# A change to a kernel

A Trainium2 kernel in Tile. Each change is traced through the code before it is run; then its result is given, and at the end why.

## The inputs

From the reference program:

~~~python
D_MODEL = 1024
BATCH = 1
SEQ = 1024
DEPTH = 1
SSM_D_INNER = D_MODEL
SSM_HEAD_DIM = 64
SSM_HEADS = SSM_D_INNER // SSM_HEAD_DIM
SSM_GROUPS = 4
SSM_STATE = 128
SSM_CONV = 4
SSM_CHUNK = 128
SSM_CONV_DIM = SSM_D_INNER + 2 * SSM_GROUPS * SSM_STATE
ATT_D = D_MODEL
ATT_HEAD_DIM = 64
ATT_HEADS = ATT_D // ATT_HEAD_DIM
ATT_BLOCK = 128
RMS_EPS = 1e-6
IN_SPLITS = (SSM_D_INNER, SSM_CONV_DIM, SSM_HEADS, ATT_D, ATT_D, ATT_D, ATT_HEADS, ATT_D, D_MODEL, D_MODEL)
IN_COLS = SSM_D_INNER + SSM_CONV_DIM + SSM_HEADS + 4 * ATT_D + ATT_HEADS + 2 * D_MODEL
kernel_name = 'hybrid_ssd_fox_gated_merge'
_drawn_inputs = setup_inputs
def setup_inputs(seed: int = 0) -> dict:
    key = jax.random.key(seed)
    ks = jax.random.split(key, 16)
    f32 = jnp.float32
    nl = DEPTH
    nrm = jax.random.normal
    x = nrm(ks[0], (BATCH, SEQ, D_MODEL), f32)
    pre_norm_g = 1.0 + 0.05 * nrm(ks[1], (nl, D_MODEL), f32)
    w_in = nrm(ks[2], (nl, D_MODEL, IN_COLS), f32) * D_MODEL ** -0.5
    conv_w = nrm(ks[3], (nl, SSM_CONV, SSM_CONV_DIM), f32) * SSM_CONV ** -0.5
    conv_b = 0.02 * nrm(ks[4], (nl, SSM_CONV_DIM), f32)
    dt0 = jnp.exp(jax.random.uniform(ks[5], (nl, SSM_HEADS), f32, minval=math.log(1e-3), maxval=math.log(1e-1)))
    dt_bias = dt0 + jnp.log(-jnp.expm1(-dt0))
    a_log = jnp.log(jax.random.uniform(ks[6], (nl, SSM_HEADS), f32, minval=1.0, maxval=16.0))
    d_skip = 1.0 + 0.1 * nrm(ks[7], (nl, SSM_HEADS), f32)
    ssm_norm_g = 1.0 + 0.05 * nrm(ks[8], (nl, SSM_D_INNER), f32)
    fgate_b = jax.random.uniform(ks[9], (nl, ATT_HEADS), f32, minval=1.0, maxval=4.0)
    w_branch_ssm = nrm(ks[10], (nl, SSM_D_INNER, D_MODEL), f32) * SSM_D_INNER ** -0.5
    w_branch_att = nrm(ks[11], (nl, ATT_D, D_MODEL), f32) * ATT_D ** -0.5
    w_out = nrm(ks[12], (nl, D_MODEL, D_MODEL), f32) * D_MODEL ** -0.5
    post_norm_g = 1.0 + 0.05 * nrm(ks[13], (nl, D_MODEL), f32)
    return {'x': x, 'pre_norm_g': pre_norm_g, 'w_in': w_in, 'conv_w': conv_w, 'conv_b': conv_b,
            'dt_bias': dt_bias, 'a_log': a_log, 'd_skip': d_skip, 'ssm_norm_g': ssm_norm_g,
            'fgate_b': fgate_b, 'w_branch_ssm': w_branch_ssm, 'w_branch_att': w_branch_att,
            'w_out': w_out, 'post_norm_g': post_norm_g}
def setup_inputs(seed=0):
    import zlib
    import numpy as np
    out = dict(_drawn_inputs(seed))
    spreads = {}
    factors = {'conv_b': 2.977}
    for name, (base, spread) in spreads.items():
        noise = np.random.default_rng([zlib.crc32(name.encode()), seed]).standard_normal(out[name].shape)
        drawn = base * np.exp(spread * noise) if base else spread * noise
        out[name] = __import__('jax').numpy.asarray(drawn.astype(out[name].dtype))
    for name, factor in factors.items():
        out[name] = (out[name] * factor).astype(out[name].dtype)
    return out
~~~

## The kernel

This version passes the check below.

~~~python
import itertools
from contextlib import ExitStack
import concourse.bass as bass
from concourse import mybir
from concourse._compat import with_exitstack
from concourse.masks import make_identity
F32 = mybir.dt.float32
F32R = mybir.dt.float32r
BF16 = mybir.dt.bfloat16
AF = mybir.ActivationFunctionType
ALU = mybir.AluOpType
AX = mybir.AxisListType
PSUM = bass.MemoryType.PSUM
P = 128
T = 1024
D = 1024
NK = D // P
NT = T // P
HALF = 512
NG = 4
HEADS = 16
EPS = 1e-6
NEG = -1.0e30
EARLY_S = 4
EARLY_A = 8
EARLY_GA = {0: (0,), 2: (1,), 4: (2,), 6: (3,), 7: (4, 5), 8: (6, 7)}
OFF_Z, OFF_X, OFF_DT = 0, 1024, 3072
OFF_B, OFF_C = 2048, 2560
OFF_Q, OFF_K, OFF_V, OFF_F = 3088, 4112, 5136, 6160
OFF_ZA, OFF_GS, OFF_GA = 6176, 7200, 8224
def _unit_columns():
    cols = {}
    for i in range(8):
        cols["z", i] = OFF_Z + P * i
        cols["x", i] = OFF_X + P * i
        cols["q", i] = OFF_Q + P * i
        cols["k", i] = OFF_K + P * i
        cols["za", i] = OFF_ZA + P * i
        cols["gs", i] = OFF_GS + P * i
        cols["ga", i] = OFF_GA + P * i
    for g in range(NG):
        cols["b", g] = OFF_B + P * g
        cols["c", g] = OFF_C + P * g
    return cols
_COLS = _unit_columns()
_UNIT = {key: i for i, key in enumerate(_COLS)}
def _interleave(main, main_cost, fill, fill_cost):
    done = [0.0, 0.0]
    gens = [main, fill]
    cost = [main_cost, max(fill_cost, 1e-9)]
    live = [True, True]
    while any(live):
        w = 0 if done[0] / cost[0] <= done[1] / cost[1] else 1
        if not live[w]:
            w = 1 - w
        try:
            done[w] += next(gens[w])
        except StopIteration:
            live[w] = False
            done[w] = 1e9
def _chain(*gens):
    for g in gens:
        yield from g
def _run(gen):
    for _ in gen:
        pass
@with_exitstack
def hybrid_layer(ctx: ExitStack, tc, a, out, dbg=None):
    nc = tc.nc
    dbg = dbg or {}
    const = ctx.enter_context(tc.tile_pool(name="const", bufs=1))
    big = ctx.enter_context(tc.tile_pool(name="big", bufs=1))
    pmm = ctx.enter_context(tc.tile_pool(name="pmm", bufs=2, space=PSUM))
    wp = ctx.enter_context(tc.tile_pool(name="wp", bufs=2))
    gp = ctx.enter_context(tc.tile_pool(name="gp", bufs=2))
    ident = const.tile([P, P], F32, name="ident")
    make_identity(nc, ident)
    identb = const.tile([P, P], BF16, name="identb")
    nc.vector.tensor_copy(identb, ident)
    onesr = const.tile([P, P], F32R, name="onesr")
    ones = onesr.bitcast(F32)
    nc.vector.memset(ones, 1.0)
    tri = const.tile([P, P], F32, name="tri")
    nc.gpsimd.affine_select(tri, ones, [[1, P]], ALU.is_ge, 0.0, base=0, channel_multiplier=-1)
    stri = const.tile([P, P], F32, name="stri")
    nc.gpsimd.affine_select(stri, ones, [[-1, P]], ALU.is_gt, 0.0, base=0, channel_multiplier=1)
    strir = const.tile([P, P], F32R, name="strir")
    nc.vector.tensor_copy(strir, stri)
    maskb = const.tile([P, P], BF16, name="maskb")
    mtmp = gp.tile([P, P], F32, tag="th", name="mtmp")
    nc.vector.tensor_scalar(mtmp, stri, 0.0, None, ALU.mult)
    nc.gpsimd.affine_select(mtmp, mtmp, [[-1, P]], ALU.is_ge, NEG, base=0, channel_multiplier=1)
    nc.vector.tensor_copy(maskb, mtmp)
    cst = const.tile([P, 128], F32, name="cst")
    nc.scalar.dma_start(cst, a["cst"])
    cw = cst[:, 0:64].rearrange("p (i j) -> p i j", j=4)
    cb = cst[:, 64:80]
    preg = cst[:, 80:88]
    ng = cst[:, 88:96]
    dsk = cst[:, 96:104]
    alog = cst[:, 104:120]
    bdf = cst[0:32, 120:121]
    epst = const.tile([P, 1], F32, name="epst")
    nc.vector.memset(epst, EPS)
    warm = const.tile([P, 1], F32, name="warm")
    nc.scalar.activation(warm, epst, AF.Sqrt)
    eps4 = const.tile([P, 1], F32, name="eps4")
    nc.vector.memset(eps4, 4.0 * EPS)
    nc.vector.tensor_scalar(cst[:, 0:80], cst[:, 0:80], 0.5, None, ALU.mult)
    f_dram = tc.dram_tile([HEADS, 2, T], F32, name="f_dram")
    ms_dram = tc.dram_tile([NK, P, T], F32, name="ms_dram")
    th_dram = tc.dram_tile([EARLY_S + EARLY_A, P, T], F32, name="th_dram")
    def load_split(src, shape):
        raw = wp.tile(shape, F32, tag="raw", name="raw")
        nc.sync.dma_start(raw, src)
        wh = wp.tile(shape, F32R, tag="wh", bufs=3, name="wh")
        nc.scalar.activation(wh, raw, AF.Copy)
        wl = wp.tile(shape, F32R, tag="wl", bufs=3, name="wl")
        nc.vector.tensor_tensor(wl, raw, wh, ALU.subtract)
        return wh, wl
    hh = big.tile([P, NK, T], F32R, tag="bigh", name="hh")
    hl = big.tile([P, NK, T], F32R, tag="bigl", name="hl")
    hhs = [hh[:, k, :] for k in range(NK)]
    hls = [hl[:, k, :] for k in range(NK)]
    def half(ch):
        return slice(ch * HALF, (ch + 1) * HALF)
    def product(src, xh, xl, evac, order=(0, 1), tiles={}):
        wh, wl = load_split(src, [P, NK, P])
        for ch in order:
            sl = half(ch)
            if ch in tiles:
                ps = tiles[ch]()
            else:
                ps = pmm.tile([P, HALF], F32, tag="mm", name="ps_in")
            for k in range(NK):
                nc.tensor.matmul(ps, wh[:, k, :], xh[k][:, sl], start=(k == 0), stop=False)
                nc.tensor.matmul(ps, wh[:, k, :], xl[k][:, sl], start=False, stop=False)
                nc.tensor.matmul(ps, wl[:, k, :], xh[k][:, sl], start=False, stop=(k == NK - 1))
            evac(ch, sl, ps)
            yield 5.2
    def project(key, evac, order=(0, 1), tiles={}):
        return product(a["wu"][_UNIT[key]], hhs, hls, evac, order, tiles)
    def early_gate(key, i):
        def evac(ch, sl, ps):
            th = gp.tile([P, HALF], F32, tag="th", name="th")
            nc.scalar.activation(th, ps, AF.Tanh, scale=0.5)
            nc.gpsimd.dma_start(th_dram[i, :, sl], th)
        return project(key, evac)
    def split_and_gate(src, pool, name, base, early):
        yh = [pool.tile([P, T], F32R, name=f"yh{i}") for i in range(NK)]
        yl = [pool.tile([P, T], F32R, name=f"yl{i}") for i in range(NK)]
        def split(i):
            nc.scalar.activation(yh[i], src[:, i, :], AF.Copy)
            nc.vector.tensor_tensor(yl[i], src[:, i, :], yh[i], ALU.subtract)
        for i in range(early, NK):
            split(i)
            def evac(ch, sl, ps, i=i):
                nc.scalar.activation(src[:, i, sl], ps, AF.Tanh, scale=0.5)
            _run(project((name, i), evac))
        for i in range(early):
            split(i)
            nc.gpsimd.dma_start(src[:, i, :], th_dram[base + i])
        return yh, yl
    def gate(ps):
        th = gp.tile([P, HALF], F32, tag="th", name="th")
        nc.scalar.activation(th, ps, AF.Tanh, scale=0.5)
        nc.vector.scalar_tensor_tensor(th, th, 1.0, ps, ALU.add, ALU.mult)
        return th
    dtn = const.tile([P, NT, 32], F32, name="dtn")
    da = const.tile([P, NT, HEADS], F32, name="da")
    dah = const.tile([P, NT, HEADS], F32R, name="dah")
    dal = const.tile([P, NT, HEADS], F32R, name="dal")
    tend = const.tile([P, NT, HEADS], F32, name="tend")
    cdec = const.tile([P, NT, HEADS], F32, name="cdec")
    with tc.tile_pool(name="pro", bufs=1, reuse_waits="tile") as pro, tc.tile_pool(
        name="prop", bufs=4, space=PSUM, reuse_waits="tile"
    ) as prop:
        ss = pro.tile([P, NT], F32, name="ss")
        rstd = pro.tile([P, NT], F32, name="rstd")
        for hf in range(2):
            xs_ = []
            for j in range(4):
                t = hf * 4 + j
                xt = pro.tile([P, D], F32, tag="xt", bufs=8, name="xt")
                nc.sync.dma_start(xt, a["x"][t * P : (t + 1) * P, :])
                sqt = pro.tile([P, D], F32, tag="sqt", bufs=1, name="sqt")
                nc.scalar.activation(sqt, xt, AF.Square, accum_out=ss[:, t : t + 1])
                nc.scalar.activation(rstd[:, t : t + 1], ss[:, t : t + 1], AF.Sqrt, bias=epst, scale=1.0 / D)
                nc.vector.reciprocal(rstd[:, t : t + 1], rstd[:, t : t + 1])
                nc.vector.tensor_scalar(xt, xt, rstd[:, t : t + 1], None, ALU.mult)
                xs_.append(xt)
            sl = half(hf)
            for k in range(NK):
                pt = prop.tile([P, HALF], F32, tag="pt", name="pt")
                for j in range(4):
                    nc.tensor.transpose(pt[:, j * P : (j + 1) * P], xs_[j][:, k * P : (k + 1) * P], ident)
                g = preg[:, k : k + 1]
                if k % 4 == 3:
                    nc.vector.tensor_scalar(hh[:, k, sl], pt, g, None, ALU.mult)
                else:
                    nc.scalar.activation(hh[:, k, sl], pt, AF.Copy, scale=g)
                nc.vector.scalar_tensor_tensor(
                    hl[:, k, sl], pt, g, hh[:, k, sl], ALU.mult, ALU.subtract
                )
    def dt_and_f(pp):
        scr = big.tile([P, NK, T], F32, tag="m", name="scr")
        dft = scr[0:32, 0, :]
        fc = scr[0:HEADS, 1, :]
        fr = scr[0:HEADS, 2:4, :]
        wdf = scr[:, 4, 0:256].rearrange("p (k c) -> p k c", k=NK)
        lo = scr[0:32, 4, 512:1024]
        u, zz, z2 = (scr[:, 5, 256 * n : 256 * n + 256].rearrange("p (c h) -> p c h", c=NT) for n in range(3))
        w_ea = scr[:, 6, 0 : 256 + HEADS]
        w = w_ea[:, 0:256].rearrange("p (c h) -> p c h", c=NT)
        ea = w_ea[:, 256:]
        nc.sync.dma_start(wdf, a["wdf"])
        nc.vector.tensor_scalar(ea, alog, -1.0, None, ALU.mult)
        dl = wp.tile([P, NK, P], F32R, tag="wh", bufs=3, name="dl")
        nc.vector.memset(dl[:, :, 64:128].bitcast(F32), 0.0)
        nc.vector.tensor_copy(dl[:, :, 0:32], wdf)
        nc.vector.tensor_tensor(dl[:, :, 32:64], wdf, dl[:, :, 0:32], ALU.subtract)
        for ch in range(2):
            sl = half(ch)
            ps = pmm.tile([P, HALF], F32, tag="mm", name="ps_df")
            for k in range(NK):
                nc.tensor.matmul(ps, dl[:, k, :], hh[:, k, sl], start=(k == 0), stop=False)
                nc.tensor.matmul(ps, dl[:, k, :], hl[:, k, sl], start=False, stop=(k == NK - 1))
            nc.scalar.activation(lo, ps[32:64, :], AF.Identity, bias=bdf)
            nc.vector.tensor_tensor(dft[:, sl], ps[0:32, :], lo, ALU.add)
        pt = pp.tile([P, HALF], F32, tag="tr", bufs=2, name="pt_df")
        for c in range(NT):
            nc.tensor.transpose(pt[:, c * 32 : (c + 1) * 32], dft[:, c * P : (c + 1) * P], ident[0:32, 0:32])
        nc.vector.tensor_copy(u, pt[:, 0 : NT * 32].rearrange("p (c h) -> p c h", c=NT))
        nc.vector.scalar_tensor_tensor(w, u, -1.0, u, ALU.mult, ALU.max)
        nc.scalar.activation(w_ea, w_ea, AF.Exp, scale=-1.0)
        nc.vector.tensor_scalar(zz, w, 2.0, None, ALU.add)
        nc.vector.reciprocal(zz, zz)
        nc.vector.tensor_tensor(zz, zz, w, ALU.mult)
        nc.vector.tensor_tensor(z2, zz, zz, ALU.mult)
        nc.vector.tensor_scalar(w, z2, 1.0 / 17.0, 1.0 / 15.0, ALU.mult, ALU.add)
        for n in (13, 11, 9, 7, 5, 3, 1):
            nc.vector.tensor_tensor(w, w, z2, ALU.mult)
            nc.vector.tensor_scalar(w, w, 1.0 / n, None, ALU.add)
        nc.vector.tensor_tensor(w, w, zz, ALU.mult)
        nc.vector.tensor_scalar(z2[:, :, 0:16], u[:, :, 0:16], 0.0, None, ALU.max)
        nc.vector.tensor_scalar(z2[:, :, 16:32], u[:, :, 16:32], 0.0, None, ALU.min)
        nc.vector.scalar_tensor_tensor(
            dtn[:, :, 0:16], w[:, :, 0:16], 2.0, z2[:, :, 0:16], ALU.mult, ALU.add
        )
        nc.vector.scalar_tensor_tensor(
            dtn[:, :, 16:32], w[:, :, 16:32], -2.0, z2[:, :, 16:32], ALU.mult, ALU.add
        )
        nc.vector.scalar_tensor_tensor(
            da, dtn[:, :, 0:16], -1.0, ea.unsqueeze(1).to_broadcast([P, NT, HEADS]), ALU.mult, ALU.mult
        )
        nc.vector.tensor_copy(dah, da)
        nc.vector.tensor_tensor(dal, da, dah, ALU.subtract)
        pe_ = pp.tile([P, HALF], F32, tag="tr", bufs=2, name="pt_te")
        nc.tensor.matmul(pe_[:, 0:P], stri, da.rearrange("p c h -> p (c h)"), start=True, stop=True)
        nc.tensor.matmul(pe_[:, P : 2 * P], ones, da.rearrange("p c h -> p (c h)"), start=True, stop=True)
        nc.scalar.activation(tend, pe_[:, 0:P].rearrange("p (c h) -> p c h", c=NT), AF.Exp)
        nc.scalar.activation(cdec, pe_[:, P : 2 * P].rearrange("p (c h) -> p c h", c=NT), AF.Exp)
        for ch in range(2):
            pf = pp.tile([P, HALF], F32, tag="tr", bufs=2, name="pt_f")
            for j in range(4):
                c = ch * 4 + j
                nc.tensor.matmul(
                    pf[0:HEADS, j * P : (j + 1) * P], dtn[:, c, 16:32], tri, start=True, stop=True
                )
            for j in range(4):
                c = ch * 4 + j
                if c == 0:
                    nc.vector.tensor_copy(fc[:, 0:P], pf[0:HEADS, 0:P])
                else:
                    nc.vector.tensor_scalar(
                        fc[:, c * P : (c + 1) * P], pf[0:HEADS, j * P : (j + 1) * P],
                        fc[:, c * P - 1 : c * P], None, ALU.add,
                    )
        nc.vector.tensor_scalar(fr[:, 0, :].bitcast(F32R), fc, -1.0, None, ALU.mult)
        nc.vector.scalar_tensor_tensor(
            fr[:, 1, :].bitcast(F32R), fc, -1.0, fr[:, 0, :], ALU.mult, ALU.subtract
        )
        nc.sync.dma_start(f_dram, fr)
        if "dtn" in dbg:
            nc.sync.dma_start(dbg["dtn"], dtn)
            nc.sync.dma_start(dbg["fc"], fc)
    with tc.tile_pool(name="ssm", bufs=1, reuse_waits="tile") as sp, tc.tile_pool(
        name="ssmp", bufs=1, space=PSUM, reuse_waits="tile"
    ) as pp:
        def conv_unit(key, tile_idx, dst):
            before = [None]
            def evac(ch, sl, ps):
                up = sp.tile([P, HALF + 4], F32, tag="u", bufs=2, name="up")
                if ch == 0:
                    nc.vector.memset(up[:, 0:3], 0.0)
                else:
                    nc.vector.tensor_copy(up[:, 0:3], before[0][:, HALF : HALF + 3])
                before[0] = up
                nc.scalar.activation(up[:, 3 : HALF + 3], ps, AF.Copy)
                d = dst[:, sl]
                nc.vector.tensor_scalar(
                    d, up[:, 3 : HALF + 3], cw[:, tile_idx, 3:4], cb[:, tile_idx : tile_idx + 1], ALU.mult, ALU.add
                )
                for j in (2, 1, 0):
                    nc.vector.scalar_tensor_tensor(
                        d, up[:, j : j + HALF], cw[:, tile_idx, j : j + 1], d, ALU.mult, ALU.add
                    )
                th = gp.tile([P, HALF], F32, tag="th", name="th")
                nc.scalar.activation(th, d, AF.Tanh)
                nc.vector.scalar_tensor_tensor(d, th, 1.0, d, ALU.add, ALU.mult)
            return project(key, evac)
        groups = {}
        def xbc(g):
            xs = [sp.tile([P, T], F32, tag="xs", bufs=4, name=f"xs{j}") for j in range(2)]
            bt = sp.tile([P, T], F32, tag="bt", bufs=2, name="bt")
            ct = sp.tile([P, T], F32, tag="ct", bufs=2, name="ct")
            groups[g] = (xs, bt, ct)
            yield from conv_unit(("b", g), 8 + g, bt)
            yield from conv_unit(("c", g), 12 + g, ct)
            for j in range(2):
                yield from conv_unit(("x", 2 * g + j), 2 * g + j, xs[j])
        def ssd(g):
            xs, bt, ct = groups[g]
            hs = slice(4 * g, 4 * g + 4)
            prev = None
            yps = None
            for c in range(NT):
                cs = slice(c * P, (c + 1) * P)
                rh = sp.tile([P, 4, P], F32R, tag="rh", bufs=2, name="rh")
                rl = sp.tile([P, 4, P], F32R, tag="rl", bufs=2, name="rl")
                tri4 = tri.unsqueeze(1).to_broadcast([P, 4, P])
                nc.gpsimd.tensor_tensor(rh, tri4, dah[:, c, hs].unsqueeze(2).to_broadcast([P, 4, P]), ALU.mult)
                nc.gpsimd.tensor_tensor(rl, tri4, dal[:, c, hs].unsqueeze(2).to_broadcast([P, 4, P]), ALU.mult)
                tr = pp.tile([P, HALF], F32, tag="tr", bufs=2, name="tr")
                nc.tensor.transpose(tr[:, 0:P], xs[0][:, cs], ident)
                nc.tensor.transpose(tr[:, P : 2 * P], xs[1][:, cs], ident)
                xdt = sp.tile([P, 4, 64], F32, tag="xdt", bufs=2, name="xdt")
                nc.vector.tensor_tensor(
                    xdt, tr[:, 0 : 2 * P].rearrange("p (h d) -> p h d", h=4),
                    dtn[:, c, hs].unsqueeze(2).to_broadcast([P, 4, 64]), ALU.mult,
                )
                nc.tensor.matmul(tr[:, 3 * P :], bt[:, cs], ct[:, cs], start=True, stop=True)
                cbm = sp.tile([P, P], F32, tag="cbm", bufs=2, name="cbm")
                nc.vector.tensor_tensor(cbm, tr[:, 3 * P :], tri, ALU.mult)
                seg = pp.tile([P, 4, P], F32, tag="sg", bufs=2, name="seg")
                nc.tensor.matmul(seg, strir, rh, start=True, stop=False)
                nc.tensor.matmul(seg, strir, rl, start=False, stop=True)
                m4 = sp.tile([P, 4, P], F32, tag="m4", bufs=2, name="m4")
                nc.scalar.activation(m4, seg, AF.Exp)
                nc.vector.tensor_tensor(m4, m4, cbm.unsqueeze(1).to_broadcast([P, 4, P]), ALU.mult)
                if c > 0:
                    eps_ = pp.tile([P, 4, P], F32, tag="sg", bufs=2, name="eps_")
                    nc.tensor.matmul(eps_, onesr, rh, start=True, stop=False)
                    nc.tensor.matmul(eps_, onesr, rl, start=False, stop=True)
                    ce = sp.tile([P, 4, P], F32, tag="ce", bufs=2, name="ce")
                    nc.scalar.activation(ce, eps_, AF.Exp)
                    nc.gpsimd.tensor_tensor(ce, ce, ct[:, cs].unsqueeze(1).to_broadcast([P, 4, P]), ALU.mult)
                if c < NT - 1:
                    nc.tensor.transpose(tr[:, 2 * P : 3 * P], bt[:, cs], ident)
                    bn = sp.tile([P, P], F32, tag="bn", bufs=2, name="bn")
                    nc.scalar.activation(bn, tr[:, 2 * P : 3 * P], AF.Copy)
                    xe = sp.tile([P, 4, 64], F32, tag="xe", bufs=2, name="xe")
                    nc.gpsimd.tensor_tensor(
                        xe, xdt, tend[:, c, hs].unsqueeze(2).to_broadcast([P, 4, 64]), ALU.mult
                    )
                    st = pp.tile([P, 4, 64], F32, tag="st", bufs=1, name="st")
                    nc.tensor.matmul(st, bn, xe, start=True, stop=True)
                    new = sp.tile([P, 4, 64], F32, tag="prev", bufs=3, name="new")
                    if c == 0:
                        nc.vector.tensor_copy(new, st)
                    else:
                        nc.gpsimd.tensor_tensor(
                            new, prev, cdec[:, c, hs].unsqueeze(2).to_broadcast([P, 4, 64]), ALU.mult
                        )
                        nc.vector.tensor_tensor(new, new, st, ALU.add)
                if c % 2 == 0:
                    yps = pp.tile([P, 2, 2 * P], F32, tag="y", bufs=1, name="yps")
                cc = slice((c % 2) * P, (c % 2 + 1) * P)
                for j in range(2):
                    for e in range(2):
                        h = 2 * j + e
                        nc.tensor.matmul(
                            yps[e * 64 : e * 64 + 64, j, cc], xdt[:, h, :], m4[:, h, :], start=True, stop=(c == 0)
                        )
                    if c > 0:
                        for e in range(2):
                            h = 2 * j + e
                            nc.tensor.matmul(
                                yps[e * 64 : e * 64 + 64, j, cc], prev[:, h, :], ce[:, h, :], start=False, stop=True
                            )
                if c < NT - 1:
                    prev = new
                if c % 2 == 1:
                    c2 = slice((c - 1) * P, (c + 1) * P)
                    for j in range(2):
                        i = 2 * g + j
                        nc.vector.scalar_tensor_tensor(
                            xs[j][:, c2], xs[j][:, c2], dsk[:, i : i + 1], yps[:, j, :], ALU.mult, ALU.add
                        )
                yield 3.5
        def z_gate(g):
            xs = groups[g][0]
            for j in range(2):
                def evac(ch, sl, ps, j=j):
                    th = gate(ps)
                    nc.vector.tensor_tensor(xs[j][:, sl], xs[j][:, sl], th, ALU.mult)
                yield from project(("z", 2 * g + j), evac)
        def ssm_norm(g):
            xs = groups[g][0]
            for ch in range(2):
                sl = half(ch)
                s0 = sp.tile([P, HALF], F32, tag="s0", name="s0")
                s1 = sp.tile([P, HALF], F32, tag="s1", name="s1")
                nc.scalar.activation(s0, xs[0][:, sl], AF.Square)
                nc.scalar.activation(s1, xs[1][:, sl], AF.Square)
                nc.gpsimd.tensor_tensor(s0, s0, s1, ALU.add)
                pv = pp.tile([P, HALF], F32, tag="tr", bufs=2, name="pv")
                nc.tensor.matmul(pv, ones, s0, start=True, stop=True)
                nc.scalar.activation(s1, pv, AF.Sqrt, bias=eps4, scale=1.0 / 256.0)
                nc.vector.reciprocal(s1, s1)
                for j in range(2):
                    i = 2 * g + j
                    nc.vector.scalar_tensor_tensor(
                        ys[:, i, sl], xs[j][:, sl], ng[:, i : i + 1], s1, ALU.mult, ALU.mult
                    )
                yield 1.0
        dt_and_f(pp)
        ys = big.tile([P, NK, T], F32, tag="m", name="ys")
        _run(xbc(0))
        for g in range(NG):
            fill, cost = [], 0.0
            if g > 0:
                fill += [z_gate(g - 1), ssm_norm(g - 1)]
                cost += 22.8
            if g < NG - 1:
                fill.append(xbc(g + 1))
                cost += 41.6
            else:
                fill += [early_gate(("gs", i), i) for i in range(2)]
                cost += 20.8
            _interleave(ssd(g), 28.0, _chain(*fill), cost)
        _run(z_gate(NG - 1))
        _run(ssm_norm(NG - 1))
        for i in range(2, EARLY_S):
            _run(early_gate(("gs", i), i))
        if "yssm" in dbg:
            for i in range(NK):
                nc.sync.dma_start(dbg["yssm"][i], ys[:, i, :])
    with tc.tile_pool(name="bra", bufs=1, reuse_waits="tile") as bp:
        yh, yl = split_and_gate(ys, bp, "gs", 0, EARLY_S)
        for i in range(NK):
            def evac(ch, sl, ps, i=i):
                nc.vector.scalar_tensor_tensor(ys[:, i, sl], ys[:, i, sl], 1.0, ps, ALU.add, ALU.mult)
                nc.gpsimd.dma_start(ms_dram[i, :, sl], ys[:, i, sl])
            _run(product(a["wbs"][i], yh, yl, evac))
    ya = big.tile([P, NK, T], F32, tag="m", name="ya")
    with tc.tile_pool(name="att", bufs=1, reuse_waits="tile") as ap, tc.tile_pool(
        name="attp", bufs=1, space=PSUM, reuse_waits="tile"
    ) as pp:
        qa = [ap.tile([P, T], F32R, name=f"qa{e}") for e in range(2)]
        ka = [ap.tile([P, T], F32R, name=f"ka{e}") for e in range(2)]
        qb = [ap.tile([P, T], F32R, name=f"qb{e}") for e in range(2)]
        kb = [ap.tile([P, T], F32R, name=f"kb{e}") for e in range(2)]
        nc.vector.memset(qb[1][0:64, :].bitcast(F32), 0.0)
        nc.vector.memset(kb[1][0:64, :].bitcast(F32), 0.0)
        nc.vector.memset(qb[0][64:66, :].bitcast(F32), 1.0)
        nc.vector.memset(qb[1][0:2, :].bitcast(F32), 1.0)
        vs = {}
        def att_v(quad):
            for j in range(2):
                vs[2 * quad + j] = ap.tile([P, NT, P], F32, tag="v", bufs=3, name=f"v{j}")
            ws = [load_split(a["wv"][quad, j], [P, 4, 2 * P]) for j in range(2)]
            for t2 in range(NT // 2):
                ps = pmm.tile([P, 2, 2 * P], F32, tag="mm", name="ps_v")
                for j in range(2):
                    t = 2 * t2 + j
                    tsl = slice(t * P, (t + 1) * P)
                    for k in range(NK):
                        wh, wl = ws[k // 4]
                        nc.tensor.matmul(ps[:, j, :], hh[:, k, tsl], wh[:, k % 4, :], start=(k == 0), stop=False)
                        nc.tensor.matmul(ps[:, j, :], hh[:, k, tsl], wl[:, k % 4, :], start=False, stop=False)
                        nc.tensor.matmul(
                            ps[:, j, :], hl[:, k, tsl], wh[:, k % 4, :], start=False, stop=(k == NK - 1)
                        )
                for j in range(2):
                    nc.scalar.activation(
                        vs[2 * quad + j][:, 2 * t2 : 2 * t2 + 2, :], ps[:, :, j * P : (j + 1) * P], AF.Copy
                    )
                yield 5.2
        def att_qk(hp):
            def evac_q(ch, sl, ps):
                for e in range(2):
                    r = slice(64 * e, 64 * e + 64)
                    o = slice(64 * (1 - e), 64 * (1 - e) + 64)
                    nc.scalar.activation(qb[e][r, sl], ps[r, :], AF.Copy, scale=0.125)
                    nc.vector.scalar_tensor_tensor(
                        qa[e][o, sl], ps[r, :], 0.125, qb[e][r, sl], ALU.mult, ALU.subtract
                    )
                    nc.sync.dma_start(qa[e][r, sl].bitcast(F32), qb[e][r, sl].bitcast(F32))
            def evac_k(ch, sl, ps):
                for e in range(2):
                    r = slice(64 * e, 64 * e + 64)
                    o = slice(64 * (1 - e), 64 * (1 - e) + 64)
                    nc.scalar.activation(ka[e][r, sl], ps[r, :], AF.Copy)
                    nc.vector.tensor_tensor(kb[e][r, sl], ps[r, :], ka[e][r, sl], ALU.subtract)
                    nc.sync.dma_start(ka[e][o, sl].bitcast(F32), ka[e][r, sl].bitcast(F32))
                    r0 = 64 * (1 - e)
                    nc.sync.dma_start(kb[e][r0 : r0 + 2, sl].bitcast(F32), f_dram[2 * hp + e, :, sl])
            held = []
            tiles = {0: lambda: pp.tile([P, HALF], F32, tag="s", bufs=3, name="ps_qk")}
            gq = project(("q", hp), lambda *x: held.append((evac_q, x)), (1, 0), tiles)
            gk = project(("k", hp), lambda *x: held.append((evac_k, x)), (1, 0), tiles)
            def evacuate():
                for fn, x in held:
                    fn(*x)
                held.clear()
            def second():
                yield next(gq)
                yield next(gk)
            def first():
                for g in (gq, gk):
                    next(g)
                    evacuate()
            return second, evacuate, first
        def att_heads(hp):
            v = vs.pop(hp)
            av = None
            for i in range(NT - 1, -1, -1):
                isl = slice(i * P, (i + 1) * P)
                n = (i + 1) * P
                cuts = (0, n) if n <= HALF else (0, 384, n) if n == 640 else (0, HALF, n)
                spans = list(zip(cuts[:-1], cuts[1:]))
                pts = []
                for e in range(2):
                    kk = slice(0, 66) if e == 0 else slice(0, 128)
                    nm = ap.tile([P, 3], F32, tag="nm", bufs=4, name="nm")
                    sm = ap.tile([P, 2], F32, tag="sm", bufs=4, name="sm")
                    ss_ = []
                    for j, (c0, c1) in enumerate(spans):
                        s = pp.tile([P, HALF], F32, tag="s", bufs=3, name="s")
                        ss_.append(s)
                        w = c1 - c0
                        last = c1 == n
                        nc.tensor.matmul(s[:, 0:w], qa[e][:, isl], ka[e][:, c0:c1], start=True, stop=False)
                        nc.tensor.matmul(s[:, 0:w], qb[e][kk, isl], kb[e][kk, c0:c1], start=False, stop=not last)
                        if last:
                            nc.tensor.matmul(s[:, w - P : w], identb, maskb, start=False, stop=True)
                        nc.vector.tensor_reduce(nm[:, j : j + 1], s[:, 0:w], AX.X, ALU.max, negate=True)
                    if len(spans) == 2:
                        nc.vector.tensor_tensor(nm[:, 2:3], nm[:, 0:1], nm[:, 1:2], ALU.min)
                    bias = nm[:, 2:3] if len(spans) == 2 else nm[:, 0:1]
                    p = ap.tile([P, NT, P], F32, tag="p", bufs=3, name="p")
                    pf = p.rearrange("p b q -> p (b q)")[:, 0:n]
                    for j, (c0, c1) in enumerate(spans):
                        nc.scalar.activation(
                            pf[:, c0:c1], ss_[j][:, 0 : c1 - c0], AF.Exp, bias=bias, accum_out=sm[:, j : j + 1]
                        )
                    if len(spans) == 2:
                        nc.vector.tensor_tensor(sm[:, 0:1], sm[:, 0:1], sm[:, 1:2], ALU.add)
                    sm = sm[:, 0:1]
                    nc.vector.reciprocal(sm, sm)
                    nc.gpsimd.tensor_scalar(pf, pf, sm, 0.5, ALU.mult, ALU.mult)
                    hp_pts = []
                    for b0 in range(0, i + 1, 4):
                        nb = min(4, i + 1 - b0)
                        tp = pp.tile([P, 4, P], F32, tag="t", bufs=2, name="tp")
                        for b in range(nb):
                            nc.tensor.transpose(tp[:, b, :], p[:, b0 + b, :], ident)
                        pt = ap.tile([P, 4, P], F32, tag="pt", bufs=6, name="pt")
                        if (e + b0 // 4) % 2 == 0:
                            nc.vector.tensor_copy(pt[:, 0:nb, :], tp[:, 0:nb, :])
                        else:
                            nc.scalar.activation(pt[:, 0:nb, :], tp[:, 0:nb, :], AF.Copy)
                        hp_pts.append(pt)
                    pts.append(hp_pts)
                if i % 4 == 3:
                    av = pp.tile([P, HALF], F32, tag="av", bufs=1, name="av")
                asl = slice((i % 4) * P, (i % 4 + 1) * P)
                for b in range(i + 1):
                    for e in range(2):
                        h0 = e * 64
                        nc.tensor.matmul(
                            av[e * 64 : e * 64 + 64, asl], v[:, b, h0 : h0 + 64], pts[e][b // 4][:, b % 4, :],
                            start=(b == 0), stop=(b == i),
                        )
                if i % 4 == 0:
                    nc.scalar.activation(ya[:, hp, half(i // 4)], av, AF.Copy)
                yield 0.6 * (i + 1)
        def att_gate(hp):
            def evac(ch, sl, ps):
                th = gate(ps)
                nc.vector.tensor_tensor(ya[:, hp, sl], ya[:, hp, sl], th, ALU.mult)
            return project(("za", hp), evac)
        _run(att_v(0))
        second, evacuate, first = att_qk(0)
        _run(second())
        evacuate()
        first()
        for hp in range(8):
            heads = att_heads(hp)
            za = [att_gate(hp - 1)] if hp > 0 else []
            early = [early_gate(("ga", i), EARLY_S + i) for i in EARLY_GA.get(hp, ())]
            if hp < 7:
                v = [att_v((hp + 1) // 2)] if hp % 2 == 1 else early
                second, evacuate, first = att_qk(hp + 1)
                _interleave(itertools.islice(heads, 4), 15.6, _chain(*v, second()), 31.2 if hp % 2 else 10.4 + 10.4 * len(v))
                evacuate()
                _interleave(heads, 6.0, _chain(*za), 10.4)
                first()
            else:
                _interleave(heads, 21.6, _chain(*za, *early), 10.4 + 10.4 * len(early))
        _run(att_gate(7))
        for i in EARLY_GA[8]:
            _run(early_gate(("ga", i), EARLY_S + i))
        if "yatt" in dbg:
            for i in range(NK):
                nc.sync.dma_start(dbg["yatt"][i], ya[:, i, :])
    with tc.tile_pool(name="brb", bufs=1, reuse_waits="tile") as bp:
        yh, yl = split_and_gate(ya, bp, "ga", EARLY_S, EARLY_A)
        mh = big.tile([P, NK, T], F32R, tag="bigh", name="mh")
        ml = big.tile([P, NK, T], F32R, tag="bigl", name="ml")
        for i in range(NK):
            def evac(ch, sl, ps, i=i):
                msr = bp.tile([P, HALF], F32, tag="msr", bufs=2, name="msr")
                nc.gpsimd.dma_start(msr, ms_dram[i, :, sl])
                m = ya[:, i, sl]
                nc.vector.scalar_tensor_tensor(m, m, 1.0, ps, ALU.add, ALU.mult)
                nc.vector.tensor_tensor(m, m, msr, ALU.add)
                nc.scalar.activation(mh[:, i, sl], m, AF.Copy)
                nc.vector.tensor_tensor(ml[:, i, sl], m, mh[:, i, sl], ALU.subtract)
            _run(product(a["wba"][i], yh, yl, evac))
        if "merged" in dbg:
            for i in range(NK):
                nc.sync.dma_start(dbg["merged"][i], ya[:, i, :])
    with tc.tile_pool(name="fin", bufs=1, reuse_waits="tile") as fp, tc.tile_pool(
        name="finp", bufs=6, space=PSUM, reuse_waits="tile"
    ) as pp:
        wo = [load_split(a["wo"][k * P : (k + 1) * P, :], [P, D]) for k in range(3)]
        woh = fp.tile([P, NK - 3, D], F32R, name="woh")
        wol = fp.tile([P, NK - 3, D], F32R, name="wol")
        for k in range(3, NK):
            raw = wp.tile([P, D], F32, tag="raw", name="raw")
            nc.sync.dma_start(raw, a["wo"][k * P : (k + 1) * P, :])
            nc.scalar.activation(woh[:, k - 3, :], raw, AF.Copy)
            nc.vector.tensor_tensor(wol[:, k - 3, :], raw, woh[:, k - 3, :], ALU.subtract)
            wo.append((woh[:, k - 3, :], wol[:, k - 3, :]))
        postg = fp.tile([P, D], F32, name="postg")
        nc.gpsimd.dma_start(postg, a["postg"])
        def out_mm(po, t, k, chs=(0, 1)):
            tsl = slice(t * P, (t + 1) * P)
            wh, wl = wo[k]
            for ch in chs:
                sl = half(ch)
                nc.tensor.matmul(po[ch], mh[:, k, tsl], wh[:, sl], start=(k == 0), stop=False)
                nc.tensor.matmul(po[ch], mh[:, k, tsl], wl[:, sl], start=False, stop=False)
                nc.tensor.matmul(po[ch], ml[:, k, tsl], wh[:, sl], start=False, stop=(k == NK - 1))
        def finish(po, t):
            tsl = slice(t * P, (t + 1) * P)
            xr = fp.tile([P, D], F32, tag="xr", bufs=2, name="xr")
            nc.gpsimd.dma_start(xr, a["x"][tsl, :])
            ot = fp.tile([P, D], F32, tag="ot", bufs=3, name="ot")
            sq = fp.tile([P, HALF], F32, tag="sq", bufs=2, name="sq")
            ssq = gp.tile([P, 2], F32, tag="ssq", name="ssq")
            for ch in range(2):
                sl = half(ch)
                nc.scalar.activation(sq, po[ch], AF.Square, accum_out=ssq[:, ch : ch + 1])
                nc.vector.tensor_tensor(ot[:, sl], po[ch], postg[:, sl], ALU.mult)
            r = ssq[:, 0:1]
            nc.vector.tensor_tensor(r, r, ssq[:, 1:2], ALU.add)
            nc.scalar.activation(r, r, AF.Sqrt, bias=eps4, scale=1.0 / D)
            nc.vector.reciprocal(r, r)
            for ch in range(2):
                sl = half(ch)
                nc.vector.scalar_tensor_tensor(ot[:, sl], ot[:, sl], r, xr[:, sl], ALU.mult, ALU.add)
                (nc.sync, nc.scalar)[ch].dma_start(out[tsl, sl], ot[:, sl])
        def out_tiles():
            return [pp.tile([P, HALF], F32, tag="po", name="po") for _ in range(2)]
        pos = [out_tiles() for t in range(3)]
        for k in range(NK):
            for t in range(3):
                out_mm(pos[t], t, k)
        for t in range(3):
            finish(pos[t], t)
        for t in range(3, NT):
            po = out_tiles()
            for ch in range(2):
                for k in range(NK):
                    out_mm(po, t, k, (ch,))
            finish(po, t)
def _layout(inp):
    import numpy as np
    f = {k: np.asarray(v) for k, v in inp.items()}
    w_in = f["w_in"][0].reshape(NK, P, -1)
    r = {"x": f["x"][0]}
    r["wu"] = np.stack([w_in[:, :, c : c + P].transpose(1, 0, 2) for c in _COLS.values()])
    wv = w_in[:, :, OFF_V : OFF_V + D].reshape(2, 4, P, 4, 2 * P)
    r["wv"] = wv.transpose(3, 0, 2, 1, 4)
    r["wdf"] = np.concatenate(
        [w_in[:, :, OFF_DT : OFF_DT + HEADS], w_in[:, :, OFF_F : OFF_F + HEADS]], axis=2
    ).transpose(1, 0, 2)
    cst = np.zeros((P, 128), np.float32)
    cst[:, 0:64] = f["conv_w"][0].reshape(4, 16, P).transpose(2, 1, 0).reshape(P, 64)
    cst[:, 64:80] = f["conv_b"][0].reshape(16, P).T
    cst[:, 80:88] = f["pre_norm_g"][0].reshape(NK, P).T
    cst[:, 88:96] = f["ssm_norm_g"][0].reshape(NK, P).T
    cst[:, 96:104] = np.repeat(f["d_skip"][0], 64).reshape(NK, P).T
    cst[:, 104:120] = f["a_log"][0]
    cst[0:16, 120] = f["dt_bias"][0]
    cst[16:32, 120] = f["fgate_b"][0]
    r["cst"] = cst
    r["postg"] = np.broadcast_to(f["post_norm_g"][0], (P, D))
    for key, name in (("wbs", "w_branch_ssm"), ("wba", "w_branch_att")):
        r[key] = f[name][0].reshape(NK, P, NK, P).transpose(2, 1, 0, 3)
    r["wo"] = f["w_out"][0]
    return {k: np.ascontiguousarray(v) for k, v in r.items()}
def kernel(**inputs):
    import concourse.bacc as bacc
    import concourse.tile as tile
    from concourse.bass_utils import run_bass_kernel_spmd
    arrays = _layout(inputs)
    nc = bacc.Bacc("TRN2", target_bir_lowering=False, num_devices=1)
    aps = {
        k: nc.dram_tensor(f"in_{k}", v.shape, mybir.dt.from_np(v.dtype), kind="ExternalInput").ap()
        for k, v in arrays.items()
    }
    o = nc.dram_tensor("out_0_dram", (T, D), F32, kind="ExternalOutput").ap()
    with tile.TileContext(nc, schedule_with_timeline_sim=True) as tc:
        hybrid_layer(tc, aps, o)
    r = run_bass_kernel_spmd(nc, [{f"in_{k}": v for k, v in arrays.items()}], core_ids=[0])
    return r.results[0]["out_0_dram"].reshape(1, T, D)
~~~

## The check

Each version is built for the chip and then run in the instruction-level simulator with its race detector on. The run must end, and the outputs must be finite and agree with the reference within bounds. A version can fail by a data race, a semaphore race, a deadlock, NaN or inf, wrong values, a read of memory that it has not written, or a refusal by the build. The simulator fills memory that was never written with NaN and refuses most reads of bytes that still belong to an earlier tile. Tile gives a tile its slot at its first write; tiles of one tag take their slots in the order in which the code first writes them, while other ready work may be reordered; a deadlock over slots is found when the kernel is built. The race detector takes semaphore waits and drains, with what follows from them, as order. Queue order serves between TensorE's matmuls and transposes, except in the row-tile case below; on another engine it does not order a compute instruction's write after an earlier compute instruction's read, whatever the distance. It also counts as data races, when nothing orders them, two engines on one PSUM bank and 32-partition quadrant, reads included; two matmuls from different row tiles of one tiling mode into one bank and quadrant; and two Pool instructions in which different Q7 cores both read or both write the same 16 partitions, the cores being counted from each operand's start partition. A wait on an engine's compute instruction covers its earlier compute instructions. Most reads of SBUF or PSUM bytes last written under another tensor's name are refused, padding included.

## Change 1, to the kernel above

~~~diff
--- before.py
+++ after.py
@@ -147,8 +147,9 @@
             nc.gpsimd.dma_start(th_dram[i, :, sl], th)
         return project(key, evac)
     def split_and_gate(src, pool, name, base, early):
-        yh = [pool.tile([P, T], F32R, name=f"yh{i}") for i in range(NK)]
-        yl = [pool.tile([P, T], F32R, name=f"yl{i}") for i in range(NK)]
+        yh, yl = [None] * NK, [None] * NK
+        for i, y in ((0, yh), (1, yh), (0, yl), (1, yl)) + tuple((i, y) for i in range(2, NK) for y in (yh, yl)):
+            y[i] = pool.tile([P, T], F32R, name="yh" if y is yh else "yl")
         def split(i):
             nc.scalar.activation(yh[i], src[:, i, :], AF.Copy)
             nc.vector.tensor_tensor(yl[i], src[:, i, :], yh[i], ALU.subtract)
@@ -414,8 +415,12 @@
                 nc.scalar.activation(s0, xs[0][:, sl], AF.Square)
                 nc.scalar.activation(s1, xs[1][:, sl], AF.Square)
                 nc.gpsimd.tensor_tensor(s0, s0, s1, ALU.add)
+                sq = [pool.tile([P, HALF], F32R, tag=tag, name="sq") for pool, tag in ((sp, "sq"), (gp, "th"))]
+                nc.gpsimd.tensor_copy(sq[0], s0)
+                nc.vector.tensor_tensor(sq[1], s0, sq[0], ALU.subtract)
                 pv = pp.tile([P, HALF], F32, tag="tr", bufs=2, name="pv")
-                nc.tensor.matmul(pv, ones, s0, start=True, stop=True)
+                for j in range(2):
+                    nc.tensor.matmul(pv, onesr, sq[j], start=(j == 0), stop=(j == 1))
                 nc.scalar.activation(s1, pv, AF.Sqrt, bias=eps4, scale=1.0 / 256.0)
                 nc.vector.reciprocal(s1, s1)
                 for j in range(2):
@@ -457,6 +462,7 @@
     with tc.tile_pool(name="att", bufs=1, reuse_waits="tile") as ap, tc.tile_pool(
         name="attp", bufs=1, space=PSUM, reuse_waits="tile"
     ) as pp:
+        v0 = ap.tile([P, NT, P], F32, tag="v", bufs=3, name="v0")
         qa = [ap.tile([P, T], F32R, name=f"qa{e}") for e in range(2)]
         ka = [ap.tile([P, T], F32R, name=f"ka{e}") for e in range(2)]
         qb = [ap.tile([P, T], F32R, name=f"qb{e}") for e in range(2)]
@@ -468,7 +474,7 @@
         vs = {}
         def att_v(quad):
             for j in range(2):
-                vs[2 * quad + j] = ap.tile([P, NT, P], F32, tag="v", bufs=3, name=f"v{j}")
+                vs[2 * quad + j] = v0 if quad + j == 0 else ap.tile([P, NT, P], F32, tag="v", bufs=3, name=f"v{j}")
             ws = [load_split(a["wv"][quad, j], [P, 4, 2 * P]) for j in range(2)]
             for t2 in range(NT // 2):
                 ps = pmm.tile([P, 2, 2 * P], F32, tag="mm", name="ps_v")
~~~

### Trace

1. The diff in order.
   - Hunk 1, `split_and_gate`: `yh` and `yl` become lists filled by a loop of sixteen `pool.tile([P, T], F32R, ...)` calls. The names change from `f"yh{i}"`/`f"yl{i}"` to `"yh"`/`"yl"`. The pools are `bra` and `brb`, both `bufs=1`.
   - Hunk 2, `ssm_norm`: two F32R tiles `sq`, one from `sp` (new tag `sq`), one from `gp` (tag `th`, 2 slots). A Pool copy, a Vector subtract, and two F32R matmuls into `pv` in place of one F32 matmul.
   - Hunk 3, `att` pool: `v0` (tag `v`, bufs 3) is made before `qa`.
   - Hunk 4, `att_v`: `vs[0]` becomes `v0`; the others are made as before.

2. Hunk 1, the loop. The sequence is (0,yh), (1,yh), (0,yl), (1,yl), then (2,yh), (2,yl), up to (7,yh), (7,yl): 4 + 12 = 16 entries, each index once per list. No `None` remains, and each `split(i)` writes `yh[i]` then `yl[i]` before any product reads them. Indexing closes.

3. Hunk 1, slots. Question: do eight tiles named `yh` with no `tag` get eight slots? Tile's default tag is the variable's name, and tiles of one tag share `bufs` slots. The older code gave each tile its own name; `qa{e}` in a `bufs=1` pool does the same, and both `qa` tiles are live at once, so there the explicit name separates slots. Here the assignee is `y[i]` and the given name is `"yh"` or `"yl"`, the same on every trip. So `bra` holds one slot of 4096 bytes for all eight `yh` and one for all eight `yl`.

4. Hunk 1, run by hand in `bra`, with `early` = `EARLY_S` = 4.
   - First trip, i=4: `nc.scalar.activation(yh[4], src[:, i, :], AF.Copy)` is the first write of tag `yh`, so `yh[4]` takes the only slot; `yl[4]` takes the other.
   - Second trip, i=5: the write of `yh[5]` needs that slot, which is free once every accessor of `yh[4]` has finished.
   - The accessors of `yh[4]` are its write, the subtract for `yl[4]`, and in every `product(a["wbs"][i], yh, yl, evac)` the k=4 matmuls with `xh[k][:, sl]`, i = 0 to 7, both halves.
   - The first of those products begins at k=0 with `xh[0]` = `yh[0]`, which is written only in the last loop, `for i in range(early): split(i)`, behind `yh[5]`, `yh[6]`, `yh[7]` in the order of first writes.

5. Could reordering break the circle? Tiles of one tag are first written in code order, so `yh[5]` precedes `yh[0]`. Within `ps`, the k=0 matmul with `start=True` precedes the k=4 matmuls of the same accumulation. So `yh[5]` waits for the release of `yh[4]`, that release waits for product 0 at k=4, that waits for k=0 reading `yh[0]`, and `yh[0]` waits behind `yh[5]`. Even without k=0, product 7 reads `yh[4]` after product 0 has read all eight tiles. The cycle does not depend on timing, and no printed `bufs` argument raises the single slot. The same shape recurs in `brb`, where `early` = 8 starts with `yh[0]`, and `yh[1]` waits for it.

6. Hunk 2, operands and writers. `s0` is the sum written by `nc.gpsimd.tensor_tensor(s0, s0, s1, ALU.add)`; the Pool copy reads the same partitions, so each Q7 core reads only what it wrote itself, and no core meets another's partitions. `sq[0]` is written in SBUF by Pool, legal because no PSUM operand is involved. The Vector subtract reads `s0` and `sq[0]`, both starting at partition 0, across a dependency that Tile tracks. `onesr` is 1.0 everywhere, set through `ones`, and is exact in F32R. The two matmuls carry start on j=0 and stop on j=1 over one bank, 512 fp32 columns = 2 KiB. The Trainium skill on PSUM says a group's first matmul carries the flag that clears the bits and the rest go without; that is what is printed. High plus low part keeps the sum of squares near fp32.

7. Hunk 2, `th` slots. Does `sq[1]` holding a `th` slot close a circle? It is released after the j=1 matmul, which needs `sq[0]`, `sq[1]` and a `tr` slot. The `th` tiles first written ahead of it end with their own readers and need nothing from this `pv`. `sq[0]` in the one `sq` slot is released by the j=0 matmul before the next half. It closes. The inner `for j` that reuses `j` does not disturb the later `for j in range(2)`.

8. Hunk 2, space while `ssm` is open, bytes per partition.
   - `big` 3 × 32768 = 98304. `wp` (2+3+3) × 4096 = 32768.
   - `const`: six tiles of 512 = 3072, two of 256 = 512, `dtn` 1024, five of 512 = 2560, three padded to 32 = 96; 7264.
   - `gp`: 4096, plus 64 for `ssq`; 4160.
   - `sp` before: `u` 2 × 2080 = 4160, `xs` 16384, `bt` and `ct` 16384, `rh` and `rl` 8192, `xdt` 2048, `cbm` 1024, `m4` 4096, `ce` 4096, `bn` 1024, `xe` 2048, `prev` 3072, `s0` and `s1` 4096; 66624. With `sq` 2048 it is 68672.
   - Sum: 211168. The Trainium skill's SBUF page gives about 208 KiB usable, so about 1,600 bytes remain. It fits.

9. Hunks 3 and 4. A slot is taken at the first write, so moving the `tile()` call of `v0` earlier claims nothing. The first writes stay `vs[0]` then `vs[1]` in `att_v(0)`; `quad + j == 0` holds only for quad 0, j 0. `vs.pop(0)` hands `v0` to `att_heads(0)`, after all four evacuations have filled its eight blocks. No other name reads it. Nothing new arises.

10. Weighing. Hunks 2 to 4 hold up under the trace. Hunk 1 folds eight simultaneously live tiles into one slot per list, and steps 4 and 5 give a wait cycle present on every schedule. A deadlock over slots is found when the kernel is built, before any value is computed, so it should be met before anything else. The remaining doubt is whether a repeated explicit name without a tag really shares the slot; the default tag rule supports that it does. The forecast is a deadlock in `bra`, at the first write of `yh[5]`.

Verdict before the run: it deadlocks (chance of passing: 6 in 100).

### Result

The version deadlocked.

~~~text
DeadlockException: Deadlock detected!
Tile yh_3852 (needed by I-3918, InstActivation from kernel.py::154) is waiting for a slot of tag 'yh' (without tag= or offset=, a tile's tag is its name) of pool 'bra' (bufs=1); all of that tag's slots are held by yh_3850.
Tile ps_in_3986 (needed by I-3987, InstMatmult from kernel.py::136) is waiting for a slot of tag 'mm' of pool 'pmm' (bufs=2); all of that tag's slots are held by ps_in_3926, ps_in_3952.
Tile wh_4172 (needed by I-4173, InstActivation from kernel.py::117) is waiting for a slot of tag 'wh' (without tag= or offset=, a tile's tag is its name) of pool 'wp' (bufs=3); all of that tag's slots are held by wh_3982, wh_4042, wh_4112.
Tile raw_4290 (needed by I-4291, InstDMACopy from kernel.py::115) is waiting for a slot of tag 'raw' (without tag= or offset=, a tile's tag is its name) of pool 'wp' (bufs=2); all of that tag's slots are held by raw_4170, raw_4230.
If the tiles on a line above must be live at the same time, raise bufs= for their tag or give some of them another tag.
  line 733, in kernel: with tile.TileContext(nc, schedule_with_timeline_sim=True) as tc:
~~~

## Trying a fix

Steps 3 to 5 found this fault: `yh_3850` is `yh[4]`, `yh_3852` is `yh[5]`, and the one slot of tag `yh` in `bra` cannot serve both. The `ps_in`, `wh` and `raw` lines queue behind it. The shared name needs its index back, for both lists; `brb` uses the same line.

~~~diff
--- before.py
+++ after.py
@@ -150,5 +150,5 @@
         yh, yl = [None] * NK, [None] * NK
         for i, y in ((0, yh), (1, yh), (0, yl), (1, yl)) + tuple((i, y) for i in range(2, NK) for y in (yh, yl)):
-            y[i] = pool.tile([P, T], F32R, name="yh" if y is yh else "yl")
+            y[i] = pool.tile([P, T], F32R, name=f"yh{i}" if y is yh else f"yl{i}")
         def split(i):
             nc.scalar.activation(yh[i], src[:, i, :], AF.Copy)
~~~

Sixteen names give sixteen slots, so no split waits for a tile that a later product reads, in `bra` or `brb`. Each pool's tiles grow to 65536 bytes, as in the passing version, below the 68672 of `sp`. The new creation order only moves addresses. What remains is a fault in hunks 2 to 4 that the deadlock hid, above all the F32R sum in `ssm_norm`; its slots, its bank and its high and low parts hold on rereading. Chance of passing: 90 in 100.

The patched version passed the check.

The pass confirms that distinct names end the deadlock in `bra`, and the same patched line serves `brb`, which the build now gets through as well. One size given before the run is short for `brb`: that pool also holds `msr`, 2 × 2048 bytes, so it takes 69632 bytes and lies above the 68672 of `sp`. It still fits, with about 700 bytes left. The patched version was not run on a chip. The patch cures the fault for the check and gives up only the shared names; the new creation order stays. Hunks 2 to 4 passed along with it, but no run tested one of them alone.

## Why change 1 failed

Without `tag=` or `offset=`, a tile's tag is its name, and the pool's `bufs` counts the slots of each tag whose tiles give no `bufs=` of their own, not of the pool. The deadlock report states the first half itself. All eight tiles of a list are needed together, since each `product` reads k = 0 to 7. Before the change, `f"yh{i}"` and `f"yl{i}"` gave every tile a tag, and so a slot, of its own, which made `bufs=1` enough.

On a chip. The build stops while the instructions are being ordered, so no program exists and nothing reaches a chip.

The trace in hindsight. Steps 3 to 5 decided it and hold. The report settles step 10's doubt whether a repeated name without a tag shares a slot.

Step 7 is false in "`sq[0]` in the one `sq` slot is released by the j=0 matmul": the Vector subtract for `sq[1]` reads `sq[0]` too, so the release waits for both. Its conclusion stands.

Recounted and right: step 2's 16 entries, step 8's 211168 bytes, and step 9's four evacuations, which fill two blocks each. The circle that step 5 names in `brb` never showed in a message, because the build stopped with `bra` in its report; the patched version passed through both pools. It also ran the split sums of squares of hunk 2, and the outputs stayed within the check's bounds.

To carry over. When a change rewrites tile creation in a loop, check that the tiles live at the same time still have a slot each, either by tags of their own or by one tag whose `bufs` is large enough for all of them. With no `tag=`, `offset=` or `bufs=` on the tile, the name is the tag, and a constant name in a `bufs=1` pool leaves one slot for all of them.
